# A change to a kernel

A Trainium2 kernel in raw Bass. Each change is traced through the code before it is run; then its result is given, and at the end why.

## The inputs

From the reference program:

~~~python
D_MODEL = 1024
BATCH = 1
SEQ = 2048
DEPTH = 2
N_MIXERS = 2
N_ATTN_LAYERS = (DEPTH + 1) // 2
N_REC_LAYERS = DEPTH // 2
HEAD_DIM = 64
N_HEADS = D_MODEL // HEAD_DIM
N_KV_HEADS = 2
GROUP = N_HEADS // N_KV_HEADS
ATTN_WIDTH = N_HEADS * HEAD_DIM
KV_WIDTH = N_KV_HEADS * HEAD_DIM
ATTN_IN = 2 * ATTN_WIDTH + 2 * KV_WIDTH
WINDOW = 128
ATTN_BLOCK = 128
ROPE_THETA = 500000.0
ROPE_DIM = HEAD_DIM // 4
REC_HEADS = 8
REC_KEY_DIM = 128
REC_VALUE_DIM = D_MODEL // REC_HEADS
FORGET_DIM = REC_HEADS * REC_KEY_DIM
REC_WIDTH = REC_HEADS * REC_VALUE_DIM
REC_IN = 2 * FORGET_DIM + 2 * REC_WIDTH
REC_CHUNK = 32
NORM_EPS = 1e-6
DEPTH_2 = 1
D_MIX = D_MODEL
GLA_HEADS = 4
GLA_DK = 64
GLA_DV = 128
GLA_KW = GLA_HEADS * GLA_DK
GLA_VW = GLA_HEADS * GLA_DV
GLA_GATE_RANK = 16
GLA_TAU = 16.0
GLA_CHUNK = 64
RWKV_HEAD = 64
RWKV_W = D_MIX - GLA_VW
RWKV_HEADS = RWKV_W // RWKV_HEAD
RWKV_DECAY_RANK = 64
RWKV_A_RANK = 64
RWKV_GN_EPS = 64e-5
GLA_IN = sum(GLA_SPLITS)
def setup_inputs(seed=0):
    out = dict(first_inputs(seed))
    for name, value in second_inputs(seed + 1).items():
        if name != "x":
            out[name + "_2"] = value
    return out
def setup_inputs(seed=0):
    import zlib
    import numpy as np
    out = dict(_drawn_inputs(seed))
    spreads = {}
    factors = {'attn_sinks': 5.612,
     'rec_gnorm_w': 3.957,
     'gla_gate_bias_2': 4.971,
     'gla_norm_w_2': 4.459,
     'rwkv_w_up_2': 4.257,
     'rwkv_a0_2': 6.77,
     'rwkv_k_k_2': 4.081,
     'rwkv_k_a_2': 3.382,
     'rwkv_ln_w_2': 4.76,
     'rwkv_ln_b_2': 22.312}
    for name, (base, spread) in spreads.items():
        noise = np.random.default_rng([zlib.crc32(name.encode()), seed]).standard_normal(out[name].shape)
        drawn = base * np.exp(spread * noise) if base else spread * noise
        out[name] = __import__('jax').numpy.asarray(drawn.astype(out[name].dtype))
    for name, factor in factors.items():
        out[name] = (out[name] * factor).astype(out[name].dtype)
    return out
~~~

## The kernel

This version passes the check below. Parts that the changes do not touch are left out, as marked.

~~~python
from contextlib import ExitStack
import numpy as np
import concourse.bass as bass
from concourse import mybir
F32 = mybir.dt.float32
F32R = mybir.dt.float32r
I32 = mybir.dt.int32
I8 = mybir.dt.int8
ACT = mybir.ActivationFunctionType
ALU = mybir.AluOpType
AX = mybir.AxisListType
P = 128
T = 2048
D = 1024
NT = T // P
KC = D // P
# ... lines 17 to 33 left out
GLA_Q, GLA_K, GLA_V, GLA_R, GLA_Z = 0, 256, 512, 1024, 1040
# ... lines 35 to 58 left out
def constant_tables():
# ... lines 60 to 71 left out
    phases = {
        "common": {"ident": (s == t), "head_ones": (s // HD == t // HD), "ones": np.ones((P, P))},
        "attention": {"band": np.concatenate([np.where(t > s, 0.0, NEG), np.where(t <= s, 0.0, NEG)], 1),
                      "freq": np.tile(inv.astype(np.float32)[None, :], (P, NT))},
# ... lines 76 to 103 left out
    def did(self, name):
        assert self.names[(self.n - self.base) % len(self.names)] == name, (name, self.names)
        self.n += 1
        return self.sem, self.each
    def by(self, name, unit=0):
        assert unit >= 0, (name, unit)
        return self.sem, self.each * (self.base + unit * len(self.names) + self.names.index(name) + 1)
    def end(self):
        return self.sem, self.each * self.n
class Banks:
    def __init__(self, aps):
        self.aps, self.order, self.place = aps, [], {}
    def take(self, *what):
        i = len(self.order)
        self.order.append(what)
        self.place[what] = self.aps[i % len(self.aps)]
        before = self.order[i - len(self.aps)] if i >= len(self.aps) else None
        return self.place[what], before
    def at(self, *what):
        return self.place[what]
def merge(*streams):
    live = [[gen, 0, count] for gen, count in streams if gen is not None]
    while live:
# ... lines 127 to 141 left out
def act(e, out, a, f, bias=0.0, scale=1.0, accum=None):
    if accum is None:
        return e.activation(out, a, f, bias=bias, scale=scale)
    return e.activation(out, a, f, bias=bias, scale=scale, accum_out=accum)
def product(pe, out, a, b, start, stop):
    pe.matmul(out, a[0], b[0], start=start, stop=False)
    pe.matmul(out, a[0], b[1], start=False, stop=False)
    return pe.matmul(out, a[1], b[0], start=False, stop=stop)
class Core:
    def __init__(self, nc, ctx, ins, spans, at):
        self.nc, self.ctx, self.ins, self.table = nc, ctx, ins, None
        self.pe, self.act, self.dve, self.pool, self.sp = nc.tensor, nc.scalar, nc.vector, nc.gpsimd, nc.sync
        self.every, self.stores, self.known = [], [], {}
        self.bank = [ctx.enter_context(nc.psum_tensor(f"bank{i}", [P, 512], F32))[:, :] for i in range(8)]
# ... lines 156 to 158 left out
        self.hT, self.hT_cut = whole("hT"), self.second_name("hT_cut", KC * T, at_byte, KC)
        at_byte = nc.sbuf_base
        self.oT, self.oT_cut = whole("oT"), self.second_name("oT_cut", KC * T, at_byte, KC)
# ... lines 162 to 231 left out
def turn_rows(k, S, banks, h, tile, half, taken):
    pe = k.pe
    b, before = banks.take(f"h{half}", tile)
    if before is not None:
        pe.wait_ge(*taken(*before))
    for j in range(4):
        c = 4 * half + j
        ins = pe.transpose(b[:, j * P:(j + 1) * P], h[:, c * P:(c + 1) * P], k.c("ident"))
    ins.then_inc(*S["pe"].did(f"t{half}"))
def keep_rows(k, S, banks, nw, tile, half):
    v = k.dve
    v.wait_ge(*S["pe"].by(f"t{half}", tile))
    v.tensor_tensor(k.hT[:, 4 * half:4 * half + 4, tile * P:(tile + 1) * P],
                    banks.at(f"h{half}", tile).rearrange("p (c t) -> p c t", c=4),
                    bc(nw[:, 4 * half:4 * half + 4], 2, P), ALU.mult).then_inc(*S["hT"].did(f"h{half}"))
def attention(k):
# ... lines 248 to 253 left out
    nw, st = k.room(KC), k.room(8)
    b_row, sinks = k.room(QKV), k.room(NH)
    cs, sn = k.room(NT * RH), k.room(NT * RH)
    pos_i = k.oT[:, 6, T // 2:T // 2 + NT].bitcast(I32)
# ... lines 258 to 269 left out
    banks = Banks(k.bank)
    U = 4 * NT
    N = norm_steps(k)
    x_got = [k.loads(f"x{i}_loaded") for i in range(2)]
    b_got, s_got, p_got, t_got = (k.loads(n) for n in ("b_row_loaded", "sinks_loaded", "positions_loaded", "table_loaded"))
    w_got = [k.loads(f"wq{c}_loaded") for c in range(KC)]
# ... lines 276 to 288 left out
    def taken(kind, n):
        at = {"h0": (N["hT"], "h0"), "h1": (N["hT"], "h1"), "g0": (Qv, "b0"), "g1": (Qv, "b1"), "g2": (Qv, "b2"),
# ... lines 291 to 298 left out
    def in_turn(norm, turn, qkv, divide, values, scores):
        for t in range(3):
            norm(t)
        run(qkv(0))
        ahead = None
        for u in range(-2, U + 1):
            step = (u + 2) % 4
            if step == 0:
                ahead = qkv((u + 2) // 4 + 1) if (u + 2) // 4 + 1 < NT else None
            if u + 5 <= NT:
                norm(u + 5)
            if 0 <= u < U:
                turn(u)
            if ahead is not None and step < 3:
                next(ahead)
                next(ahead)
            if -1 <= u < U - 1:
                divide(u + 1)
            if u >= 1:
                values(u - 1)
            if u + 2 < U:
                scores(u + 2)
            if ahead is not None:
                for _ in range((2, 2, 3)[step] if step < 3 else 9):
                    next(ahead, None)
    def no_turn(u):
        pass
    def on_sp():
        def load_x(t):
            if t >= 2:
                sp.wait_ge(*N["dve"].by("scaled", t - 2))
            sp.dma_start(x_at[t % 2], x_in[t * P:(t + 1) * P, :]).then_inc(*x_got[t % 2].did("in"))
        for t in range(2):
            load_x(t)
# ... lines 333 to 337 left out
        for c in range(KC):
            sp.dma_start(wq[:, c], w_in[c * P:(c + 1) * P, 0:QKV]).then_inc(*w_got[c].did("in"))
        for t in range(2, NT):
            load_x(t)
    def on_pe():
        def norm(t):
            if t >= 1:
                pe.wait_ge(*N["dve"].by("scaled", t - 1))
                for half in range(2):
                    turn_rows(k, N, banks, h_at[(t - 1) % 2], t - 1, half, taken)
        def qkv(t):
            for i, (c0, n) in enumerate(((0, 512), (512, 512), (1024, 256))):
                b, before = banks.take(f"g{i}", t)
                if i == 0:
                    pe.wait_ge(*N["hT"].by("h1", t))
                if before is not None:
                    pe.wait_ge(*taken(*before))
                for c in range(KC):
                    if t == 0 and i == 0:
                        pe.wait_ge(*w_got[c].by("in"))
# ... lines 358 to 364 left out
            for half in range(2):
                b, before = banks.take(f"q{half}", t)
                if half == 0:
                    pe.wait_ge(*Qv.by("turned", t))
                if before is not None:
                    pe.wait_ge(*taken(*before))
# ... lines 371 to 374 left out
            b, before = banks.take("k", t)
            pe.wait_ge(*Qv.by("dup", t))
            if before is not None:
                pe.wait_ge(*taken(*before))
# ... lines 379 to 382 left out
        def scores(u):
            t, g, quad, lo = view(u)
# ... lines 385 to 387 left out
            for par in range(2):
                b, before = banks.take(f"s{par}", u)
                if before is not None:
                    pe.wait_ge(*taken(*before))
                pair.append(b)
            for j in range(2):
                for par in range(2):
                    blk = 4 * g + 2 * quad + j
                    rows = slice(64 * par, 64 * par + 64)
                    ins = pe.matmul(pair[par][:, j * 256 + lo:(j + 1) * 256], qT[rows, blk * P:(blk + 1) * P],
                                    k_pair[t % 2][rows, g, lo // P:2, :], start=True, stop=True)
            ins.then_inc(*s_pe.did("s"))
        def turn(u):
            t = u // 4
            pe.wait_ge(*d_v.by("p", u))
            for s in range(0 if t else 1, 2):
                b, before = banks.take(f"t{s}", u)
                if before is not None:
                    pe.wait_ge(*taken(*before))
# ... lines 407 to 409 left out
        def values(u):
            t, g, quad, _ = view(u)
            first = 0 if t else 1
            b, before = banks.take("o", u)
            pe.wait_ge(*t1_a.by("t", u))
            if before is not None:
                pe.wait_ge(*taken(*before))
            pair = probT4(u).rearrange("p s (j r) q -> p s r j q", r=2)
            for par in range(2):
                for s in range(first, 2):
                    ins = pe.matmul(b[64 * par:64 * par + 64, 0:2 * P], v_keep[:, (t - 1 + s) % 3, g * HD:(g + 1) * HD],
                                    pair[:, s, par, :, :], start=(s == first), stop=(s == 1))
            ins.then_inc(*o_pe.did("o"))
        in_turn(norm, turn, qkv, no_turn, values, scores)
    def on_act():
        def rope():
            for i, out in enumerate((sn, cs)):
                a.wait_ge(*rope_v.by(f"r4{i}"))
                act(a, out, k.oT[:, 7, 3 * NT * RH:4 * NT * RH], ACT.Sin).then_inc(*rope_a.did(("sin", "cos")[i]))
        def norm(t):
            if t < NT:
                a.wait_ge(*x_got[t % 2].by("in", t // 2))
                if t >= 2:
                    a.wait_ge(*N["pe"].by("t1", t - 2))
                act(a, h_at[t % 2], x_at[t % 2], ACT.Square,
                    accum=st[:, 4 * (t % 2):4 * (t % 2) + 1]).then_inc(*N["act"].did("sq"))
        def qkv(t):
# ... lines 437 to 441 left out
            act(a, v_keep[:, t % 3, :], x_tile[:, V0:V0 + P], ACT.Copy).then_inc(*Qa.did("v"))
            yield
            for half in range(2):
# ... lines 445 to 447 left out
                act(a, qT[:, half * 512:(half + 1) * 512], banks.at(f"q{half}", t), ACT.Copy).then_inc(*Qa.did(f"q{half}"))
            kv = banks.at("k", t)[:, 0:2 * P].rearrange("p (g t) -> p g t", g=2)
            a.wait_ge(*Qpe.by("k", t))
            act(a, k_pair[t % 2][:, :, 1, :], kv, ACT.Copy)
            act(a, k_pair[(t + 1) % 2][:, :, 0, :], kv, ACT.Copy).then_inc(*Qa.did("k"))
            yield
        def scores(u):
            mx, ng, rs, se, dn, rc = stats(u)
            lo = view(u)[3]
            a.wait_ge(*s_v.by("ng", u))
            for h in range(QUAD):
                e = act(a, prob4(u)[:, h, lo:], prob4(u)[:, h, lo:], ACT.Exp, bias=ng[:, h:h + 1], accum=rs[:, h:h + 1])
# ... lines 460 to 462 left out
        def turn(u):
            for s in range(0 if u >= 4 else 1, 2):
# ... lines 465 to 470 left out
                act(a, probT4(u)[:, s], banks.at(f"t{s}", u).rearrange("p (h q) -> p h q", h=QUAD),
                    ACT.Copy).then_inc(*(t1_a if s else t0_a).did("t"))
        rope()
        in_turn(norm, turn, qkv, no_turn, no_turn, scores)
    def on_pool():
        for t in range(NT):
            s0 = 4 * (t % 2)
            pool.wait_ge(*N["dve"].by("mean", t))
            pool.tensor_tensor(st[:, s0 + 2:s0 + 3], st[:, s0 + 1:s0 + 2], k.eps_col(-0.5), ALU.pow).then_inc(*N["pool"].did("root"))
    def on_dve():
        def rope():
            n = NT * RH
            pos, ang, turn, red = (k.oT[:, 7, i * n:(i + 1) * n] for i in range(4))
            v.wait_ge(*p_got.by("in"))
            v.tensor_copy(pos[:, 0:NT], pos_i).then_inc(*rope_v.did("pos"))
            v.wait_ge(*t_got.by("in"))
            v.wait_ge(*rope_v.by("pos"))
            v.tensor_tensor(ang.rearrange("p (n f) -> p n f", f=RH), freq.rearrange("p (n f) -> p n f", f=RH),
                            bc(pos[:, 0:NT], 2, RH), ALU.mult).then_inc(*rope_v.did("ang"))
            two_pi = 2.0 * np.pi
            hi = float(np.float32(6.28125))
            mid = float(np.round((two_pi - hi) * 2.0 ** 20) / 2.0 ** 20)
            low = float(two_pi - hi - mid)
            magic = float(1.5 * 2.0 ** 23)
            most = float(np.float32(np.pi) - np.float32(1e-6))
            for i, quarter in enumerate((0.0, 0.25)):
# ... lines 497 to 503 left out
                stt(v, red, turn, -hi, ang, ALU.mult, ALU.add).then_inc(*rope_v.did(f"r0{i}"))
# ... lines 505 to 512 left out
        def norm(t):
            s0 = 4 * (t % 2)
            if t < NT:
                v.wait_ge(*N["act"].by("sq", t))
                ts(v, st[:, s0 + 1:s0 + 2], st[:, s0:s0 + 1], 1.0 / D, ALU.mult, EPS, ALU.add).then_inc(*N["dve"].did("mean"))
                v.wait_ge(*N["pool"].by("root", t))
                ts(v, h_at[t % 2], x_at[t % 2], st[:, s0 + 2:s0 + 3], ALU.mult).then_inc(*N["dve"].did("scaled"))
            if t >= 1:
                for half in range(2):
                    keep_rows(k, N, banks, nw, t - 1, half)
        def qkv(t):
            for i, (c0, n) in enumerate(((0, 512), (512, 512), (1024, 256))):
# ... lines 525 to 530 left out
                v.tensor_tensor(x_tile[:, c0:c0 + n], banks.at(f"g{i}", t)[:, 0:n], b_row[:, c0:c0 + n],
# ... lines 532 to 551 left out
        def divide(u):
            mx, ng, rs, se, dn, rc = stats(u)
            lo = view(u)[3]
# ... lines 555 to 559 left out
            for h in range(QUAD):
                d = ts(v, prob4(u)[:, h, lo:], prob4(u)[:, h, lo:], rc[:, h:h + 1], ALU.mult, 0.5, ALU.mult)
            d.then_inc(*d_v.did("p"))
        def values(u):
# ... lines 564 to 566 left out
            v.tensor_copy(k.oT[:, blk:blk + 2, t * P:(t + 1) * P],
                          banks.at("o", u)[:, 0:2 * P].rearrange("p (j q) -> p j q", j=2)).then_inc(*o_v.did("o"))
        def scores(u):
            t, g, quad, lo = view(u)
# ... lines 571 to 575 left out
            for par in range(2):
                for j in range(2):
                    h = 2 * j + par
                    m = v.tensor_tensor_reduce(
                        out=prob4(u)[:, h, lo:], in0=banks.at(f"s{par}", u)[:, j * 256 + lo:(j + 1) * 256],
                        in1=band[:, lo:], scale=HD ** -0.5, scalar=sinks[:, h0 + h:h0 + h + 1],
# ... lines 582 to 586 left out
        v.tensor_copy(nw, k.cols("pre0")).then_inc(*nw_ok.did("set"))
# ... lines 588 to 592 left out
        in_turn(norm, no_turn, qkv, divide, values, scores)
# ... lines 594 to 598 left out
def attention_gate(k):
# ... lines 600 to 608 left out
    bank = lambda n: k.bank[n % 8]
    cols = lambda g: slice(g * G, (g + 1) * G)
    w_got = [k.loads(f"wz{i}_loaded") for i in range(2)]
    w_a, w_p = k.steps("wz_rounded", "hi"), k.steps("wz_rest", "lo")
    h_a, h_v = k.steps("h_rounded", "hi"), k.steps("h_rest", "lo")
    z_pe, z_a = k.steps("z_products", "z"), k.steps("z_tanh", "th")
    b_v, z_v = k.steps("z_bias", "set", "half"), k.steps("z_gated", "u", "o")
    def in_turn(columns, cut, unit):
        columns(0)
        for f in range(KC):
            for g in range(NG):
                if f == 0:
                    cut(g)
                if g == 1 and f + 1 < KC:
                    columns(f + 1)
                unit(f, g, f * NG + g)
    def nothing(*_):
        pass
    def on_sp():
        def columns(f):
            if f >= 2:
                sp.wait_ge(*z_pe.by("z", (f - 1) * NG - 1))
            sp.dma_start(raw[f % 2], k.columns_of(w_in, Z0 + f * P, P)).then_inc(*w_got[f % 2].did("in"))
        in_turn(columns, nothing, nothing)
    def on_pe():
        def unit(f, g, n):
            if g == 0:
                pe.wait_ge(*w_p.by("lo", f))
            if n >= 8:
                pe.wait_ge(*z_v.by("u", n - 8))
            for c in range(KC):
                if f == 0:
                    pe.wait_ge(*h_v.by("lo", g * KC + c))
                ins = product(pe, bank(n), (w_hi[f % 2][:, c, :], w_lo[f % 2][:, c, :]),
                              (h_hi[:, c, cols(g)], k.hT_cut[:, c, cols(g)]), start=(c == 0), stop=(c == KC - 1))
            ins.then_inc(*z_pe.did("z"))
        in_turn(nothing, nothing, unit)
    def on_act():
        def columns(f):
            a.wait_ge(*w_got[f % 2].by("in", f // 2))
            act(a, w_hi[f % 2], raw[f % 2], ACT.Copy).then_inc(*w_a.did("hi"))
        def cut(g):
            for c in range(KC):
                act(a, h_hi[:, c, cols(g)], k.hT[:, c, cols(g)], ACT.Copy).then_inc(*h_a.did("hi"))
        def unit(f, g, n):
            if n == 0:
                a.wait_ge(*b_v.by("half"))
            a.wait_ge(*z_pe.by("z", n))
            if n >= 2:
                a.wait_ge(*z_v.by("o", n - 2))
            k.tanh(th[n % 2], bank(n), bias=hb[:, f:f + 1], scale=0.5).then_inc(*z_a.did("th"))
        in_turn(columns, cut, unit)
    def on_pool():
        def columns(f):
            pool.wait_ge(*w_a.by("hi", f))
            pool.tensor_tensor(w_lo[f % 2], raw[f % 2], w_hi[f % 2], ALU.subtract).then_inc(*w_p.did("lo"))
        in_turn(columns, nothing, nothing)
    def on_dve():
        def cut(g):
            for c in range(KC):
                v.wait_ge(*h_a.by("hi", g * KC + c))
                v.tensor_tensor(k.hT_cut[:, c, cols(g)], k.hT[:, c, cols(g)], h_hi[:, c, cols(g)],
                                ALU.subtract).then_inc(*h_v.did("lo"))
        def unit(f, g, n):
            o = k.oT[:, f, cols(g)]
            v.wait_ge(*z_a.by("th", n))
            stt(v, ub[n % 2], bank(n), zb[:, f:f + 1], o, ALU.add, ALU.mult).then_inc(*z_v.did("u"))
            v.wait_ge(*z_v.by("u", n))
            stt(v, o, th[n % 2], 1.0, ub[n % 2], ALU.add, ALU.mult).then_inc(*z_v.did("o"))
        v.tensor_copy(zb, k.cols("att_zb")).then_inc(*b_v.did("set"))
        v.wait_ge(*b_v.by("set"))
        ts(v, hb, zb, 0.5, ALU.mult).then_inc(*b_v.did("half"))
        in_turn(nothing, cut, unit)
    on_sp()
    on_pe()
    on_act()
    on_pool()
    on_dve()
def finish_layer(k, x_in, x_out, w_out, bias, post_w, next_w, last_w):
    k.phase()
    pe, a, v, pool, sp = k.pe, k.act, k.dve, k.pool, k.sp
    (wo, wo_lo), (_, wo_hi) = ([x.rearrange("p (c n) -> p c n", c=KC) for x in k.room_cut(KC * D)] for _ in range(2))
    rows = [(name, k.room(D), src) for name, src in (("b", bias), ("p", post_w), ("l", last_w)) if src is not None]
    row = {name: at for name, at, _ in rows}
    nw = k.room(KC) if next_w is not None else None
    x_at, y_at, junk, st = k.rooms(2, D), k.rooms(2, D), k.room(D), k.room(16)
    part = lambda ap, t: ap[:, :, t * P:(t + 1) * P]
    banks = Banks(k.bank)
    w_got = [k.loads(f"wo{c}_loaded") for c in range(KC)]
    r_got = k.loads("rows_loaded")
    x_got = [k.loads(f"x{i}_loaded") for i in range(2)]
    stored = [k.loads(f"x{i}_stored") for i in range(2)]
    for s in stored:
        if s not in k.stores:
            k.stores.append(s)
    w_a, w_v = k.steps("wo_rounded", "hi"), k.steps("wo_rest", "lo")
    c_a, c_p = k.steps("o_rounded", "hi"), k.steps("o_rest", "lo")
    nw_ok = k.steps("norm_weights", "set")
    m_pe = k.steps("out_products", "m0", "m1")
    squares = ("sq0", "sq1") if post_w is not None else ("sq1",)
    y_names = ("y0", "y1")
    if bias is not None:
        y_v, y_a = k.steps("out_biased", *y_names), None
    else:
        y_v, y_a = None, k.steps("out_copied", *y_names)
    y_ok = y_v or y_a
    s_a = k.steps("out_squares", *squares)
    s_p = k.steps("out_root", *(f"root{q[2]}" for q in squares))
    s_v = k.steps("out_scaled", *(("mean0", "post") if post_w is not None else ()), "new", "mean1", "o")
    N = {"pe": k.steps("norm_turned", "t0", "t1"), "hT": k.steps("hT_written", "h0", "h1")}
    def taken(kind, n):
# ... lines 720 to 744 stand in the diff
                sp.dma_start(x_out[t * P:(t + 1) * P, :], junk).then_inc(*stored[t % 2].did("in"))
# ... lines 746 to 757 stand in the diff
                if n == 0:
                    pe.wait_ge(*c_p.by("lo", t))
# ... lines 760 to 767 stand in the diff
                ins.then_inc(*m_pe.did(f"m{n}"))
        def rest(t):
            if last_w is None:
# ... lines 771 to 777 stand in the diff
        def rest(t):
            s0, y, x = 8 * (t % 2), y_at[t % 2], x_at[t % 2]
            if y_a is not None:
                for n in range(2):
                    a.wait_ge(*m_pe.by(f"m{n}", t))
                    if t >= 2 and n == 0:
                        a.wait_ge(*s_p.by("root1", t - 2))
                    act(a, y[:, n * 512:(n + 1) * 512], banks.at(f"m{n}", t), ACT.Copy).then_inc(*y_a.did(f"y{n}"))
            if post_w is not None:
                a.wait_ge(*y_ok.by("y1", t))
                if t >= 1:
                    a.wait_ge(*N["pe"].by("t1", t - 1))
# ... lines 790 to 799 stand in the diff
            pool.tensor_tensor(part(k.oT_cut, t), part(k.oT, t), part(k.hT_cut, t), ALU.subtract).then_inc(*c_p.did("lo"))
        def root(t, which):
            s0 = 8 * (t % 2) + 4 * which
            pool.wait_ge(*s_v.by(f"mean{which}", t))
            pool.tensor_tensor(st[:, s0 + 2:s0 + 3], st[:, s0 + 1:s0 + 2], k.eps_col(-0.5),
                               ALU.pow).then_inc(*s_p.did(f"root{which}"))
        def rest(t):
# ... lines 807 to 813 stand in the diff
            v.wait_ge(*s_a.by(f"sq{which}", t))
            ts(v, st[:, s0 + 1:s0 + 2], st[:, s0:s0 + 1], 1.0 / D, ALU.mult, EPS, ALU.add).then_inc(*s_v.did(f"mean{which}"))
        def rest(t):
            s0, y, x = 8 * (t % 2), y_at[t % 2], x_at[t % 2]
            if y_v is not None:
                for n in range(2):
                    v.wait_ge(*m_pe.by(f"m{n}", t))
                    if t >= 2 and n == 0:
                        v.wait_ge(*s_p.by("root1", t - 2))
                    v.tensor_tensor(y[:, n * 512:(n + 1) * 512], banks.at(f"m{n}", t), row["b"][:, n * 512:(n + 1) * 512],
                                    ALU.add).then_inc(*y_v.did(f"y{n}"))
            if post_w is not None:
                mean(t, 0)
                v.wait_ge(*s_p.by("root0", t))
                stt(v, y, y, st[:, s0 + 2:s0 + 3], row["p"], ALU.mult, ALU.mult).then_inc(*s_v.did("post"))
                v.wait_ge(*s_v.by("post", t))
            else:
                v.wait_ge(*y_ok.by("y1", t))
            v.wait_ge(*x_got[t % 2].by("in", t // 2))
            v.tensor_tensor(x, x, y, ALU.add).then_inc(*s_v.did("new"))
            mean(t, 1)
            v.wait_ge(*s_p.by("root1", t))
            if last_w is not None:
                if t >= 1:
                    v.wait_ge(*stored[(t - 1) % 2].by("in", (t - 1) // 2))
                stt(v, junk, x, st[:, s0 + 6:s0 + 7], row["l"], ALU.mult, ALU.mult).then_inc(*s_v.did("o"))
                return
            if t >= 1 and post_w is None:
                v.wait_ge(*N["pe"].by("t1", t - 1))
            ts(v, junk, x, st[:, s0 + 6:s0 + 7], ALU.mult).then_inc(*s_v.did("o"))
            for half in range(2):
                keep_rows(k, N, banks, nw, t, half)
        for c in range(KC):
            v.wait_ge(*w_a.by("hi", c))
            v.tensor_tensor(wo_lo[:, c, :], wo[:, c, :], wo_hi[:, c, :], ALU.subtract).then_inc(*w_v.did("lo"))
        if next_w is not None:
# ... lines 850 to 856 stand in the diff
    on_pool()
    on_dve()
def recurrence(k):
    k.phase()
    nc, pe, a, v, pool, sp = k.nc, k.pe, k.act, k.dve, k.pool, k.sp
    w_in = k.ins["rec_w_in"][0]
    heads = D // RK
    w_at = [k.room_cut(2 * KC * RK) for _ in range(4)]
    raw = [x[0].rearrange("p (s c n) -> p s c n", s=2, c=KC)[:, 0] for x in w_at]
    w_lo, w_hi = ([x[1].rearrange("p (s c n) -> p s c n", s=2, c=KC)[:, s] for x in w_at] for s in range(2))
    q_at, k_at, b_at, z_at, v_at, th_at = (k.rooms(2, G) for _ in range(6))
    tf_at, lg_at = k.room(G), k.room(G)
    d_at, e_at = k.rooms(3, G), k.rooms(3, G)
    sc_at, eb_at, qt_at, kt_at, e0_at = (k.room(G) for _ in range(5))
    state = k.rooms(5, RK)
    o, w = k.spans["recurrence"]
    k.tables["recurrence"] = k.room(w)
    width = LEVELS * G // 2
    sel = k.room(width // 4).bitcast(I8)
    kept = k.room(heads * RK)
    lb = k.room(8 * KC)
    l0, l1, lm, bb, ab, nb = (lb[:, i * KC:(i + 1) * KC] for i in range(6))
    gn = k.room(1)
    fb, kb = Banks(k.bank[0:4]), Banks(k.bank[4:8])
    visits = [(half, h) for half in range(2) for h in range(heads)]
    UN = 2 * len(visits)
    unit = lambda u: (visits[u // 2][1], 2 * visits[u // 2][0] + u % 2)
    hi_of = lambda g: (k.oT_cut if g < NG // 2 else k.hT_cut)[:, :, ((g + NG // 2) % NG) * G:((g + NG // 2) % NG + 1) * G]
    cols = lambda g: slice(g * G, (g + 1) * G)
    view = lambda ap, H: ap.rearrange("p (n a i) -> p n a i", a=2, i=H)
    v4 = lambda ap: split_of(ap, 4)
    w_got = [k.loads(f"wr{i}_loaded") for i in range(4)]
    t_got, sel_got = k.loads("table_loaded"), k.loads("select_loaded")
    w_a = [k.steps(f"wr{i}_rounded", "hi") for i in range(4)]
    w_p = [k.steps(f"wr{i}_rest", "lo") for i in range(4)]
    h_a, h_v = k.steps("h_rounded", "hi"), k.steps("h_rest", "lo")
    set_v = k.steps("bounds_prepared", "sel", "lb0", "lb1", "gn", "half", "max", "x0", "x1", "sum", "rc", "share", "bb", "nb", "least", "ab")
    set_a = k.steps("bounds_exp", "l0", "l1")
    Fpe = k.steps("front_products", "q", "z", "f", "v", "vt")
    Fa = k.steps("front_scalar", "thq", "thz", "thf", "lg", "v", "dx", "vt")
    Fv = k.steps("front_vector", "q", "z", "k", "b", "e1", "e2")
    Fp = k.steps("front_pool", "d")
    Bpe = k.steps("back_products", "diag", *(f"l{l}" for l in range(LEVELS)), "kt", "ds", "o", "norm")
    Ba = k.steps("back_scalar", *(f"dx{l}" for l in range(1, 6)), "dx6", "eb", "dk", "sq", "ln", "rs")
    Bv = k.steps("back_vector", "e1_1", "e2_1", "diag", *(x for l in range(5) for x in (f"e1_{l + 2}", f"e2_{l + 2}", f"s{l}")),
                 "qt", "dk", "s5", "s6", "kt", "st0", "st1", "st2", "st3", "on", "out")
    Bp = k.steps("back_pool", *(f"d{l}" for l in range(1, 7)), "dk")
    def taken_front(kind, u):
        at = {"q": (Fv, "q"), "z": (Fv, "z"), "f": (Fa, "thf"), "v": (Fa, "v"), "vt": (Fa, "vt")}
        s, name = at[kind]
        return s.by(name, u)
    def taken_back(kind, u):
        at = {"diag": (Bv, "diag"), "kt": (Bv, "kt"), "ds": (Bv, "st3"), "o": (Bv, "on"), "norm": (Ba, "ln")}
        s, name = at[kind] if kind in at else (Bv, kind)
        return s.by(name, u)
    def in_turn(front, back):
        run(front(0))
        for u in range(UN):
            merge((front(u + 1) if u + 1 < UN else None, 36), (back(u), 23))
    def piece_due(u, after):
        i = {"q": 2, "z": 0, "f": 3, "v": 1}[after]
        visit = u // 2 + (1 if after != "q" else 0)
        due = u % 2 == 0 and visit >= 1 if after == "q" else u % 2 == 1 and visit < len(visits)
        return (i, visit) if due else (None, None)
    th = lambda u, i: th_at[(3 * u + i) % 2]
    d_of = lambda u, i: d_at[(8 * u + i) % 3]
    e_of = lambda u, i: e_at[(7 * u + i) % 3]
    def on_sp():
        def load(i, visit):
            if visit:
                pe_name = {0: "q", 3: "z", 1: "f", 2: "v"}[i]
                sp.wait_ge(*Fpe.by(pe_name, 2 * visit - 1))
            h = visits[visit][1]
            sp.dma_start(raw[i], k.columns_of(w_in, i * D + h * RK, RK)).then_inc(*w_got[i].did("in"))
        sp.dma_start(k.tables["recurrence"], k.ins["table"][:, o:o + w]).then_inc(*t_got.did("in"))
        sp.dma_start(k.oT[:, 0, 0:width], k.ins["select"]).then_inc(*sel_got.did("in"))
# ... lines 933 to 935 left out
    def on_pe():
        def project(i, name, u):
            h, g = unit(u)
            b, before = fb.take(name, u)
            if u % 2 == 0:
                pe.wait_ge(*w_p[i].by("lo", u // 2))
            if before is not None:
                pe.wait_ge(*taken_front(*before))
            for c in range(KC):
                if h == 0 and i == 0:
                    pe.wait_ge(*h_v.by("lo", g * KC + c))
                ins = product(pe, b, (w_hi[i][:, c, :], w_lo[i][:, c, :]), (hi_of(g)[:, c, :], k.hT_cut[:, c, cols(g)]),
# ... lines 948 to 951 left out
        def front(u):
# ... lines 953 to 961 left out
            b, before = fb.take("vt", u)
# ... lines 963 to 970 left out
        def back(u):
# ... lines 972 to 974 left out
            b, before = kb.take("diag", u)
# ... lines 976 to 983 left out
            for l in range(LEVELS):
# ... lines 985 to 988 left out
                b, before = kb.take(f"s{l}", u)
# ... lines 990 to 1001 left out
            b, before = kb.take("kt", u)
# ... lines 1003 to 1011 left out
            b, before = kb.take("ds", u)
# ... lines 1013 to 1021 left out
            b, before = kb.take("o", u)
# ... lines 1023 to 1038 left out
            b, before = kb.take("norm", u)
# ... lines 1040 to 1045 left out
        in_turn(front, back)
# ... lines 1047 to 1064 left out
    def on_act():
        def split(i, visit):
            if i is not None:
                a.wait_ge(*w_got[i].by("in", visit))
                act(a, w_hi[i], raw[i], ACT.Copy).then_inc(*w_a[i].did("hi"))
# ... lines 1070 to 1073 left out
        def front(u):
            h, g = unit(u)
            if h == 0:
# ... lines 1077 to 1080 left out
                for c in range(KC):
                    act(a, hi_of(g)[:, c, :], k.hT[:, c, cols(g)], ACT.Copy).then_inc(*h_a.did("hi"))
# ... lines 1083 to 1107 left out
            act(a, th(u, 2), fb.at("v", u), ACT.Copy).then_inc(*Fa.did("v"))
# ... lines 1109 to 1112 left out
            act(a, v_at[u % 2], fb.at("vt", u), ACT.Copy).then_inc(*Fa.did("vt"))
# ... lines 1114 to 1151 left out
        in_turn(front, back)
    def on_pool():
        def split(i, visit):
            if i is not None:
                pool.wait_ge(*w_a[i].by("hi", visit))
                pool.tensor_tensor(w_lo[i], raw[i], w_hi[i], ALU.subtract).then_inc(*w_p[i].did("lo"))
# ... lines 1158 to 1210 left out
        in_turn(front, back)
    def on_dve():
        def front(u):
            h, g = unit(u)
            q, kk, b, z = q_at[u % 2], k_at[u % 2], b_at[u % 2], z_at[u % 2]
            if h == 0:
                for c in range(KC):
                    v.wait_ge(*h_a.by("hi", g * KC + c))
                    v.tensor_tensor(k.hT_cut[:, c, cols(g)], k.hT[:, c, cols(g)], hi_of(g)[:, c, :],
                                    ALU.subtract).then_inc(*h_v.did("lo"))
# ... lines 1221 to 1237 left out
        def halves(u, l, e, d, s, first, second):
            H = 1 << l
            e4, d4 = view(e, H), view(d, H)
            v.tensor_tensor(e4[:, :, 0, :], d4[:, :, 0, :], view(k_at[u % 2], H)[:, :, 0, :], ALU.mult).then_inc(*s.did(first))
# ... lines 1242 to 1317 left out
        in_turn(front, back)
# ... lines 1319 to 1324 left out
def gla(k):
# ... lines 1326 to 1328 left out
    fb, kb = Banks(k.bank[0:3]), Banks(k.bank[3:8])
# ... lines 1330 to 1332 left out
    first = {"q": GLA_Q, "k": GLA_K, "v": GLA_V, "z": GLA_Z}
# ... lines 1334 to 1352 left out
    w_got = {name: k.loads(f"gla_{name}_loaded") for name in wide}
# ... lines 1354 to 1373 left out
    def in_turn(front, back):
        run(front(0))
        for u in range(UN):
            merge((front(u + 1) if u + 1 < UN else None, 19), (back(u), 14))
    def on_sp():
        def piece(p, name):
# ... lines 1380 to 1383 left out
            sp.dma_start(w_at[name], k.columns_of(w_in, first[name] + p * n, n)).then_inc(*w_got[name].did("in"))
# ... lines 1385 to 1390 left out
    def on_pe():
# ... lines 1392 to 1397 left out
        def bank(kind, u):
            b, before = fb.take(kind, u)
# ... lines 1400 to 1402 left out
        def back_bank(kind, u):
            b, before = kb.take(kind, u)
# ... lines 1405 to 1407 left out
        def lows():
            pe.wait_ge(*g_got[0].by("in"))
            for g in range(NG):
                b = bank("low", g)
                gen = project(b, wg, 0, g, m=16)
                while True:
                    try:
                        next(gen)
                    except StopIteration as done:
                        done.value.then_inc(*l_pe.did("low"))
                        break
        def front(u):
            p, g = units[u]
            for h in range(2):
                b = bank(f"z{h}", u)
                if g == 0 and h == 0:
                    pe.wait_ge(*w_got["z"].by("in", p))
# ... lines 1425 to 1427 left out
            b = bank("g", u)
# ... lines 1429 to 1433 left out
            for name in "qk":
                b = bank(name, u)
                if g == 0:
                    pe.wait_ge(*w_got[name].by("in", p))
                ins = yield from project(b, w_at[name], 0, g)
                ins.then_inc(*Fpe.did(name))
            if g == 0:
                pe.wait_ge(*w_got["v"].by("in", p))
            for half in range(2):
                b = bank(f"v{half}", u)
# ... lines 1444 to 1501 left out
        in_turn(front, back)
    def on_act():
        def front(u):
# ... lines 1505 to 1529 left out
            for half in range(2):
# ... lines 1531 to 1533 left out
                act(a, vvv(u)[:, 2 * half:2 * half + 2, :], fb.at(f"v{half}", u).rearrange("p (u n) -> p u n", u=2),
                    ACT.Copy).then_inc(*Fa.did(f"v{half}"))
            yield
        def back(u):
            a.wait_ge(*Bpe.by("kt", u))
            act(a, kt_at, kb.at("kt", u), ACT.Copy).then_inc(*Ba.did("kt"))
# ... lines 1540 to 1555 left out
        for g in range(NG):
            a.wait_ge(*l_pe.by("low", g))
            act(a, low[0:16, g * G:(g + 1) * G], fb.at("low", g)[0:16, :], ACT.Copy).then_inc(*l_a.did("low"))
        in_turn(front, back)
# ... lines 1560 to 1563 left out
    def on_dve():
# ... lines 1565 to 1627 left out
        in_turn(front, back)
# ... lines 1629 to 1633 left out
def delta_rule(k):
    k.phase()
    nc, pe, a, v, pool, sp = k.nc, k.pe, k.act, k.dve, k.pool, k.sp
    fb, sb, vb, cb = (Banks(k.bank[2 * i:2 * i + 2]) for i in range(4))
# ... lines 1638 to 1664 left out
    half = lambda i: slice(64 * i, 64 * i + 64)
# ... lines 1666 to 1672 left out
    w_got = [k.loads(f"wd{i}_loaded") for i in range(4)]
# ... lines 1674 to 1694 left out
    def taken(kind, u):
# ... lines 1696 to 1703 left out
    def in_turn(carry, solve, scores, factors, front):
        for i in range(UN + 4):
            at = lambda stream, back: stream(i - back) if 0 <= i - back < UN else None
            merge((at(carry, 4), 5), (at(solve, 3), 10), (at(scores, 2), 7), (at(factors, 1), 6), (at(front, 0), 22))
# ... lines 1708 to 1719 left out
    def on_sp():
# ... lines 1721 to 1724 left out
        for p in range(4):
# ... lines 1726 to 1729 left out
            for i, c0 in enumerate((RW_R, RW_K, RW_V, RW_Z)):
                sp.dma_start(wv[:, i], k.columns_of(w_in, c0 + p * P, P)).then_inc(*w_got[i].did("in"))
    def on_pe():
        mm = pe.matmul
        def bank(ring, kind, u):
            b, before = ring.take(kind, u)
            if before is not None:
                pe.wait_ge(*taken(*before))
# ... lines 1738 to 1744 left out
        def gates():
            pe.wait_ge(*first_got.by("in"))
            for g in range(NG):
                b = bank(fb, "w", g)
# ... lines 1749 to 1751 left out
        def front(u):
            p, g = groups[u]
            cs = slice(g * GD, (g + 1) * GD)
            for i, name in enumerate(("w0", "a0")):
                b = bank(fb, name, u)
# ... lines 1757 to 1764 left out
            for i, name in ((3, "z"), (0, "r"), (1, "k"), (2, "v")):
                b = bank(fb, name, u)
                if g == 0:
                    pe.wait_ge(*w_got[i].by("in", p))
# ... lines 1769 to 1774 left out
        def factors(u):
            yield
            yield
            b = bank(cb, "ss", u)
# ... lines 1779 to 1783 left out
            b = bank(cb, "bn", u)
# ... lines 1785 to 1787 left out
        def halve(l, u, ring, s, came, t1, vec):
            b = bank(ring, f"l{l}a", u)
# ... lines 1790 to 1794 left out
            b = bank(ring, f"l{l}b", u)
# ... lines 1796 to 1803 left out
        def scores(u):
            beta, kappa = beta_at[u % 2], kappa_at[u % 2]
            b = bank(sb, "tr", u)
# ... lines 1807 to 1811 left out
            b2 = [bank(sb, f"m{h}", u) for h in range(2)]
# ... lines 1813 to 1817 left out
            b2 = [bank(sb, f"x{h}", u) for h in "ab"]
# ... lines 1819 to 1824 left out
        def solve(u):
            beta_tm, kappa_tm, v_tm = (tm_at[u % 2][:, i * P:(i + 1) * P] for i in range(3))
            rh3, wu3 = by_h(rh_at[u % 2]), by_h(wu_at)
            b = bank(vb, "lk", u)
# ... lines 1829 to 1836 left out
            b = bank(vb, "wu", u)
# ... lines 1838 to 1843 left out
            b2 = [bank(vb, f"gu{c}", u) for c in range(2)]
# ... lines 1845 to 1852 left out
            b = bank(vb, "ry", u)
# ... lines 1854 to 1859 left out
        def carry(u):
            p, g = groups[u]
            for c in range(2):
                b = bank(cb, f"c{c}", u)
# ... lines 1864 to 1872 left out
            b = bank(cb, "y", u)
# ... lines 1874 to 1880 left out
            b = bank(cb, "mean", u)
# ... lines 1882 to 1884 left out
            b = bank(cb, "var", u)
# ... lines 1886 to 1889 left out
        in_turn(carry, solve, scores, factors, front)
    def on_act():
        def before(kind, first, n):
            s = shift[kind]
            if first:
                return act(a, s[:, 0:1], cols[:, 0:1], ACT.Copy, scale=0.0)
            return act(a, s[:, 0:1], s[:, n:n + 1], ACT.Copy)
        def shifted(kind, b, j, n):
            return act(a, shift[kind][:, 1:n + 1], b[:, 0:n], ACT.Identity, scale=col("mu", j))
        def front(u):
            p, g = groups[u]
            for name, slot, done in (("w0", 0, "gl"), ("a0", 1, "av")):
                a.wait_ge(*Fpe.by(name, u))
                if u:
                    a.wait_ge(*Fv.by(done, u - 1))
# ... lines 1905 to 1944 left out
        def scores(u):
            b = sb.at("tr", u)
            a.wait_ge(*Spe.by("tr", u))
            act(a, by_h(rh_at[u % 2])[:, :, 0:64], by_h(b[:, 0:P]), ACT.Copy).then_inc(*Sa.did("a"))
            act(a, tm_at[u % 2], b[:, P:4 * P], ACT.Copy).then_inc(*Sa.did("tm"))
            for _ in range(7):
                yield
        def solve(u):
            a.wait_ge(*Vpe.by("lk", u))
            act(a, by_h(rh_at[u % 2])[:, :, 64:128], by_h(vb.at("lk", u)[:, 0:P]), ACT.Copy).then_inc(*Va.did("lk"))
# ... lines 1955 to 1957 left out
            act(a, wu_at, vb.at("wu", u)[:, 0:2 * P], ACT.Copy).then_inc(*Va.did("wu"))
# ... lines 1959 to 1961 left out
            act(a, yi_at[u % 2], vb.at("ry", u)[:, P:2 * P], ACT.Copy).then_inc(*Va.did("yi"))
# ... lines 1963 to 1986 left out
        in_turn(carry, solve, scores, factors, front)
# ... lines 1988 to 1993 left out
    def on_dve():
# ... lines 1995 to 2127 left out
        in_turn(carry, solve, scores, factors, front)
# ... lines 2129 to 2154 left out
def kernel(**inputs):
# ... lines 2156 to 2159 left out
    arrays, ins = {}, {}
# ... lines 2161 to 2163 left out
        ins[name] = nc.dram_tensor(f"in_{name}", a.shape, mybir.dt.from_np(a.dtype), kind="ExternalInput").ap()
    positions = np.ascontiguousarray(np.asarray(inputs["positions"]).reshape(NT, P).T)
# ... lines 2166 to 2168 left out
        ins[name] = nc.dram_tensor(name, a.shape, mybir.dt.from_np(a.dtype), kind="ExternalInput").ap()
# ... lines 2170 to 2175 left out
~~~

## The check

Each version is built for the chip and then run in the instruction-level simulator with its race detector on. The run must end, and the outputs must be finite and agree with the reference within bounds. A version can fail by a data race, a semaphore race, a deadlock, NaN or inf, wrong values, a read of memory that it has not written, or a refusal by the build. The simulator fills memory that was never written with NaN and refuses most reads of bytes that still belong to an earlier tile.

## Change 1, to the kernel above

~~~diff
--- before.py
+++ after.py
@@ -720,25 +720,32 @@
         if kind[0] == "m":
             return y_ok.by("y" + kind[1], n)
         return N["hT"].by(kind, n)
-    def in_turn(cut, first, rest):
-        cut(0)
-        cut(1)
-        for t in range(NT):
-            if t + 2 < NT:
-                cut(t + 2)
+    AT_ONCE = 4
+    def in_turn(cut, begin, first, rest):
+        for t in range(AT_ONCE):
+            cut(t)
+        begin()
+        done = 0
+        for t in range(AT_ONCE, NT):
+            cut(t)
             first(t)
-            if t:
-                rest(t - 1)
-        rest(NT - 1)
-    def nothing(t):
+            while done < min(2 * (t - AT_ONCE + 1), t - 1):
+                rest(done)
+                done += 1
+        for t in range(done, NT):
+            rest(t)
+    def nothing(t=None):
         pass
     def on_sp():
-        def first(t):
+        def load_x(t):
             if t >= 2:
                 sp.wait_ge(*s_v.by("o", t - 2))
                 if last_w is None:
                     sp.wait_ge(*stored[t % 2].by("in", t // 2 - 1))
             sp.dma_start(x_at[t % 2], x_in[t * P:(t + 1) * P, :]).then_inc(*x_got[t % 2].did("in"))
+        def begin():
+            load_x(0)
+            load_x(1)
         def rest(t):
             if last_w is not None:
                 sp.wait_ge(*s_v.by("o", t))
@@ -746,12 +753,27 @@
             else:
                 sp.wait_ge(*s_v.by("new", t))
                 sp.dma_start(x_out[t * P:(t + 1) * P, :], x_at[t % 2]).then_inc(*stored[t % 2].did("in"))
+            if t + 2 < NT:
+                load_x(t + 2)
         for c in range(KC):
             sp.dma_start(wo[:, c, :], w_out[c * P:(c + 1) * P, :]).then_inc(*w_got[c].did("in"))
         for name, at, src in rows:
             sp.dma_start(at, src.unsqueeze(0).broadcast_to([P, D])).then_inc(*r_got.did("in"))
-        in_turn(nothing, first, rest)
+        in_turn(nothing, begin, nothing, rest)
     def on_pe():
+        def begin():
+            held = [[banks.take(f"m{n}", t)[0] for n in range(2)] for t in range(AT_ONCE)]
+            for c in range(KC):
+                pe.wait_ge(*w_v.by("lo", c))
+                for t in range(AT_ONCE):
+                    if c == 0:
+                        pe.wait_ge(*c_p.by("lo", t))
+                    for n in range(2):
+                        ins = product(pe, held[t][n], (part(k.hT_cut, t)[:, c, :], part(k.oT_cut, t)[:, c, :]),
+                                      (wo_hi[:, c, n * 512:(n + 1) * 512], wo_lo[:, c, n * 512:(n + 1) * 512]),
+                                      start=(c == 0), stop=(c == KC - 1))
+                        if c == KC - 1:
+                            ins.then_inc(*m_pe.did(f"m{n}"))
         def first(t):
             for n in range(2):
                 b, before = banks.take(f"m{n}", t)
@@ -760,8 +782,6 @@
                 if before is not None:
                     pe.wait_ge(*taken(*before))
                 for c in range(KC):
-                    if t == 0 and n == 0:
-                        pe.wait_ge(*w_v.by("lo", c))
                     ins = product(pe, b, (part(k.hT_cut, t)[:, c, :], part(k.oT_cut, t)[:, c, :]),
                                   (wo_hi[:, c, n * 512:(n + 1) * 512], wo_lo[:, c, n * 512:(n + 1) * 512]),
                                   start=(c == 0), stop=(c == KC - 1))
@@ -771,7 +791,7 @@
                 pe.wait_ge(*s_v.by("o", t))
                 for half in range(2):
                     turn_rows(k, N, banks, junk, t, half, taken)
-        in_turn(nothing, first, rest)
+        in_turn(nothing, begin, first, rest)
     def on_act():
         def cut(t):
             act(a, part(k.hT_cut, t), part(k.oT, t), ACT.Copy).then_inc(*c_a.did("hi"))
@@ -790,10 +810,11 @@
                 act(a, junk, y, ACT.Square, accum=st[:, s0:s0 + 1]).then_inc(*s_a.did("sq0"))
             a.wait_ge(*s_v.by("new", t))
             act(a, y, x, ACT.Square, accum=st[:, s0 + 4:s0 + 5]).then_inc(*s_a.did("sq1"))
-        for c in range(KC):
-            a.wait_ge(*w_got[c].by("in"))
-            act(a, wo_hi[:, c, :], wo[:, c, :], ACT.Copy).then_inc(*w_a.did("hi"))
-        in_turn(cut, nothing, rest)
+        def begin():
+            for c in range(KC):
+                a.wait_ge(*w_got[c].by("in"))
+                act(a, wo_hi[:, c, :], wo[:, c, :], ACT.Copy).then_inc(*w_a.did("hi"))
+        in_turn(cut, begin, nothing, rest)
     def on_pool():
         def cut(t):
             pool.wait_ge(*c_a.by("hi", t))
@@ -807,7 +828,7 @@
             if post_w is not None:
                 root(t, 0)
             root(t, 1)
-        in_turn(cut, nothing, rest)
+        in_turn(cut, nothing, nothing, rest)
     def on_dve():
         def mean(t, which):
             s0 = 8 * (t % 2) + 4 * which
@@ -850,7 +871,7 @@
             v.tensor_copy(nw, k.cols(next_w)).then_inc(*nw_ok.did("set"))
             v.wait_ge(*nw_ok.by("set"))
         v.wait_ge(*r_got.end())
-        in_turn(nothing, nothing, rest)
+        in_turn(nothing, nothing, nothing, rest)
     on_sp()
     on_pe()
     on_act()
~~~

### Trace

Step 1. The hunks, in order.
- `in_turn` in `finish_layer`: gains `begin` and `AT_ONCE = 4`. Cuts 0..3 run first, then `begin`, then for t = 4..15 `cut(t)`, `first(t)` and a batch of `rest`.
- SP: `first` becomes `load_x`. Loads 0 and 1 go in `begin`, load t+2 follows the store of t. Touches `x_at`, `x_got`, `stored`, `s_v`.
- PE: `begin` takes m0/m1 for tiles 0..3 (all eight banks) and runs with c outermost. `first` loses its `w_v` wait.
- ACT: the `wo_hi` rounding moves after cuts 0..3.
- Pool and DVE: only the new argument in the `in_turn` call.

Step 2. Schedule by hand, NT = 16. At t = 4 the bound is min(2, 3) = 2, so rest(0) and rest(1) run. At t = 5 it is min(4, 4) = 4: rest(2), rest(3). At t = 6 it is min(6, 5) = 5: rest(4). At t = 15 it is min(24, 14) = 14, so rest(13) runs; the tail runs rest(14) and rest(15). Every tile gets one `rest` on each engine. `first` covers 4..15 and `begin` covers 0..3, so every tile gets its products.

Step 3. Do the `did` names keep their cycle in PE `begin`? Increments occur only at c = 7, with t outside n: m0, m1 for tile 0, then tiles 1, 2, 3. That is the order `k.steps("out_products", "m0", "m1")` wants. Eight interleaved accumulation groups are open at once. The PSUM page warns about two groups in one bank and quadrant; here each group has its own bank, because eight takes walk `self.aps[i % 8]`, so no `start` clears another's bits.

Step 4. Is the removed `w_v` wait replaced? `begin` has `pe.wait_ge(*w_v.by("lo", c))` for each c before any use, and `first(4)` is later in the same PE stream. The weights it reads are therefore ready. DVE produces `lo` after `w_a.by("hi", c)`, and ACT produces that after four cuts that wait on nothing in this stretch. Pool's `lo` for cuts 0..3 needs only ACT's `hi`. `begin` can complete.

Step 5. SP loads. `load_x(2)` sits at the end of `rest(0)`, after the store of tile 0. It waits on `s_v.by("o", 0)` and, for `last_w is None`, on `stored[0].by("in", 0)`, which the store just ahead supplies. ACT's read of x for `sq1` precedes `mean1`, hence `o`. The slot is free when overwritten, and nothing circular arises from SP alone.

Step 6. Bank order on PE for `last_w is None`, with index i:
- 0..7: m0,0 m1,0 m0,1 m1,1 m0,2 m1,2 m0,3 m1,3
- 8, 9: m0,4 m1,4 (`before` = m0,0 and m1,0)
- 10, 11: h0,0 h1,0 from rest(0) (`before` = m0,1 and m1,1)
- 12, 13: h0,1 h1,1 (`before` = m0,2 and m1,2)
- 14, 15: m0,5 m1,5 (`before` = m0,3 and m1,3)
- 16, 17: h0,2 h1,2 (`before` = m0,4 and m1,4)

For an m, `taken` returns `y_ok.by("y" + kind[1], n)`. The question is whether each evacuation can happen before the transposition that waits for it.

Step 7. Case with `bias` given, so `y_ok` is DVE's. `turn_rows` for tile 0, half 0 waits on y0 of tile 1. On DVE, y0 of tile 1 is the first instruction group of `rest(1)`. It comes after `rest(0)`, which ends in `keep_rows(k, N, banks, nw, 0, 0)` with `v.wait_ge(*S["pe"].by("t0", 0))`. The increment of t0 for tile 0 is on the transpose that PE has not reached. PE waits for DVE's y0(1), and DVE waits for PE's t0(0): a closed cycle.

Step 8. Case without `bias`, so ACT copies y. Tile 0: h0,0 needs y0(1). ACT `rest(0)` ends at `sq1`, which needs `new` of tile 0, and DVE gives that before its `keep_rows(0)`. ACT then does y0(1) and y1(1) with no PE dependence beyond m0/m1 of tile 1. This passes. Tile 1: h0,1 needs y0(2). ACT `rest(1)` needs `t1` of tile 0 (with `post_w`) and `new` of tile 1, both reachable, and y0(2) needs `root1` of tile 0. It passes. first(5) needs y0(3): ACT `rest(2)` needs `t1` of tile 1 and `new` of tile 2, and both come, as `load_x(2)` is in SP's `rest(0)`.

Step 9. Tile 2 in the same case. PE's h0,2 waits on y0(4), which ACT issues at the head of `rest(4)`, after all of `rest(3)`. With `post_w`, ACT `rest(3)` holds `a.wait_ge(*N["pe"].by("t1", t - 1))`, i.e. t1 of tile 2, which PE issues after the stalled h0,2. Without `post_w`, ACT `rest(3)` still holds `a.wait_ge(*s_v.by("new", t))` for tile 3. DVE issues `new(3)` in its `rest(3)`, behind `keep_rows` of tile 2, which waits on t0 of tile 2. Both variants close a cycle: PE waits for ACT's y0(4), and ACT waits on PE directly or through DVE.

Step 10. Could one of these waits already be satisfied by another increment? `by` gives a distinct count in each stream's own sequence: y0(4) is ordinal 9 in the two-name list, and only y1(3), ordinal 8, has been given. Nothing else increments that semaphore in the printed lines, and a queue does not skip a blocked wait.

Step 11. Is the transposing path taken at all? The `finish_layer` calls are left out. With `last_w` given, PE's `rest` does nothing and only m banks recycle, so that call would run through. The recurrence, however, reads `k.hT`, which a preceding finish with `last_w is None` writes through `keep_rows`. At least that call runs PE's `rest` with `turn_rows`.

Step 12. Remaining: ACT `begin` and Pool's cuts use distinct tile columns, and `y_at` reuse is guarded by `root1` of t-2. No unordered access shows before the stall. The bank lookahead is the fault: products run further ahead than the evacuations placed in stream order. It stalls on every schedule, at tile 0 with a bias and at tile 2 without one. Forecast: the run does not end.

Verdict before the run: it deadlocks (chance of passing: 3 in 100).

### Result

The version deadlocked.

~~~text
DeadlockException: Deadlock detected!
simulate(): machine quiescent with 39 timeline(s) still parked — deadlock:
  core 0 I-6628: parked on SemWait { wait: SyncWait { sync_type: semaphore, id: 167, ant_name: Some("out_scaled"), wait_mode: sem_ge_imm, wait_value: Some(8), wait_reg: None }, receive_overhead_ns: 0 }
  core 0 I-6953: parked on SemWait { wait: SyncWait { sync_type: semaphore, id: 164, ant_name: Some("out_biased"), wait_mode: sem_ge_imm, wait_value: Some(3), wait_reg: None }, receive_overhead_ns: 29 }
  core 0 I-7714: parked on SemWait { wait: SyncWait { sync_type: semaphore, id: 164, ant_name: Some("out_biased"), wait_mode: sem_ge_imm, wait_value: Some(4), wait_reg: None }, receive_overhead_ns: 4 }
  core 0 I-7814: parked on SemWait { wait: SyncWait { sync_type: semaphore, id: 167, ant_name: Some("out_scaled"), wait_mode: sem_ge_imm, wait_value: Some(6), wait_reg: None }, receive_overhead_ns: 35 }
[cut]
~~~

## Trying a fix

Step 7 found this. `out_biased` 3 is PE's y0(1); 4 is ACT's y1(1). With five `out_scaled` names, 8 is SP's new(1) and 6 Pool's mean0(1). The message is cut. Step 9's cycle needs the same cure: transpositions up to t-2 before `first(t)`.

~~~diff
--- before.py
+++ after.py
@@ -729,8 +729,8 @@
         for t in range(AT_ONCE, NT):
             cut(t)
-            first(t)
-            while done < min(2 * (t - AT_ONCE + 1), t - 1):
+            while done < t - 1:
                 rest(done)
                 done += 1
+            first(t)
         for t in range(done, NT):
             rest(t)
~~~

After `begin`, the bank pairs go h0 on m0, h1 on m1, h2 on m2, m4 on m3, h3 on h0, m5 on h1, h4 on h2, m6 on m4. Each wait needs only transpositions issued earlier, with or without a bias. The four-tile start stays. Cuts 5 and later now follow more of `rest`, but none of those needs `first` of the same t. A race hidden by the deadlock remains the risk, a modest one. Chance of passing: 88 in 100.

The patched version passed the check.

The run confirms that the deadlock is gone and that no race showed behind it; the patched version was not run on a chip. The patch cures the fault and keeps the four-tile `begin`. It gives up issuing `first(t)` ahead of the transposition of tile t-2, so from `first(4)` on the order of `first` and `rest` is again the one before the change. "Cuts 5 and later now follow more of `rest`" is false: `cut(5)` alone does, by `rest(2)`. "Step 9's cycle needs the same cure" asks too much: without a bias, transpositions up to t-3 before `first(t)` already break that cycle. It is the bias case that needs t-2, since h of tile 2 would otherwise wait on y of tile 3, which DVE issues behind `keep_rows` of tile 2.

## Why change 1 failed

The deciding rule comes from the code: each engine's stream is in order, so a bank's next taker may wait only on an evacuation that does not depend on what the taker, or anything after it in its stream, will produce. A wait that stands ahead of the evacuation in its own stream counts, and so does one that comes through another engine. Before the change, h of tile 0 took fresh entries 4 and 5, h of tile 1 waited on y of tile 0, and h of tiles 2 to 14 on h of tile t-2. A chip would hang too, since no increment can break the cycle.

The trace in hindsight. Step 7 decided it, with the bank list of step 6; both hold. The results bear out that a call with `bias` reaches the transposing path, and the wait values fit `post_w` being set there. DVE's wait on t0 of tile 0 is not among the printed lines; it follows from `keep_rows`. Step 11 rested on left-out calls and inferred the path from `recurrence` reading `k.hT`. Step 12's "distinct tile columns" does not fit ACT's `begin`, which writes `wo_hi` from `wo` and touches no tile column; the forecast does not rest on it. The no-bias stall at tile 2 in steps 8 and 9, and the `last_w` call running through, were not shown by the failing run. The patched version passed, but that does not test either of them alone.

To carry over. When products are issued further ahead on a shared bank ring, list the ring's entries and check, for each `before`, that the engine emptying that bank does so ahead of any wait, direct or through another engine, on what the taker or a later instruction of its stream is about to produce.
